# A change to a kernel

A Trainium2 kernel in Tile. Each change is traced through the code before it is run; then its result is given, and at the end why.

## The inputs

From the reference program:

~~~python
D_MODEL = 2048
BATCH = 1
SEQ = 256
DEPTH = 2
N_MIXERS = 4
ROPE_THETA = 500000.0
ROT_FRACTION = 4
NORM_EPS = 1e-6
NEG_INF = -1e30
Q_BLOCK = 128
MOBA_HEADS = D_MODEL // 128
MOBA_HEAD_DIM = 128
MOBA_BLOCK = 256
MOBA_TOPK = 3
MOBA_Q_CHUNK = 32
MLA_HEADS = D_MODEL // 128
MLA_Q_RANK = D_MODEL // 4
MLA_KV_RANK = D_MODEL // 4
MLA_NOPE_DIM = 128
MLA_ROPE_DIM = 64
MLA_V_DIM = 128
SWA_HEADS = D_MODEL // 64
SWA_KV_HEADS = SWA_HEADS // 8
SWA_HEAD_DIM = 64
SWA_WINDOW = 128
DIFF_HEADS = D_MODEL // 256
DIFF_HEAD_DIM = 128
D_FF = ((8 * D_MODEL // 3 + 255) // 256) * 256
CONV_WIDTH = 3
kernel_name = 'hybrid_moba_mla_swa_diff_convffn'
F32 = jnp.float32
~~~

The reference program's inputs, by name, type and shape:

~~~text
x: float32 [1, 256, 2048]
attn_norm: float32 [2, 2048]
ffn_norm: float32 [2, 2048]
moba_wq: float32 [1, 2048, 2048]
moba_wk: float32 [1, 2048, 2048]
moba_wv: float32 [1, 2048, 2048]
moba_gq: float32 [1, 128]
moba_gk: float32 [1, 128]
moba_wo: float32 [1, 2048, 2048]
mla_wq_a: float32 [1, 2048, 512]
mla_g_qa: float32 [1, 512]
mla_wq_b: float32 [1, 512, 3072]
mla_wkv_a: float32 [1, 2048, 576]
mla_g_kva: float32 [1, 512]
mla_wkv_b: float32 [1, 512, 4096]
mla_g_qn: float32 [1, 128]
mla_g_kn: float32 [1, 128]
mla_g_qr: float32 [1, 64]
mla_g_kr: float32 [1, 64]
mla_wo: float32 [1, 2048, 2048]
swa_wq: float32 [0, 2048, 2048]
swa_wk: float32 [0, 2048, 256]
swa_wv: float32 [0, 2048, 256]
swa_gq: float32 [0, 64]
swa_gk: float32 [0, 64]
swa_sinks: float32 [0, 32]
swa_wo: float32 [0, 2048, 2048]
diff_wq: float32 [0, 2048, 2048]
diff_wk: float32 [0, 2048, 2048]
diff_wv: float32 [0, 2048, 2048]
diff_gq: float32 [0, 128]
diff_gk: float32 [0, 128]
diff_lq1: float32 [0, 128]
diff_lk1: float32 [0, 128]
diff_lq2: float32 [0, 128]
diff_lk2: float32 [0, 128]
diff_g_sub: float32 [0, 256]
diff_wo: float32 [0, 2048, 2048]
ffn_w_gate: float32 [2, 2048, 5632]
ffn_w_up: float32 [2, 2048, 5632]
ffn_conv_w: float32 [2, 3, 5632]
ffn_conv_b: float32 [2, 5632]
ffn_w_down: float32 [2, 5632, 2048]
~~~

## The kernel

This version passes the check below. Parts that the changes do not touch are left out, as marked.

~~~python
import math
from contextlib import ExitStack
import numpy as np
import concourse.bass as bass
import concourse.tile as tile
from concourse import mybir
# ... lines 7 to 12 stand in the diff
P = 128
S = 256
D = 2048
NT = S // P
KD = D // P
H = 16
DFF = 5632
NF = DFF // P
EPS = 1e-6
NEG = -1e30
# ... lines 23 to 34 stand in the diff
class Stream:
    def __init__(self, nc, raw_pool, part_pool, units):
        self.nc, self.raw_pool, self.part_pool = nc, raw_pool, part_pool
        self.units = units
        self.pieces = [(u, i, n) for u, (_, k, n) in enumerate(units) for i in range(k)]
        self.raw, self.parts = {}, {}
        self.loaded = self.split_to = 0
    def load(self, upto):
        while self.loaded < min(upto, len(self.units)):
            u = self.loaded
            src, k, n = self.units[u]
            t = self.raw_pool.tile([P, 4 * 512], F32, name="raw")
            self.nc.sync.dma_start(t[:, : k * n], src)
            self.raw[u] = t
            self.loaded += 1
    def begin(self, load_x):
# ... lines 51 to 58 stand in the diff
        self.load(2)
        load_x(8, 12)
        self.load(3)
        load_x(12, 16)
    def split(self, upto):
        while self.split_to < min(upto, len(self.pieces)):
            i = self.split_to
            u, j, n = self.pieces[i]
            self.load(u + AHEAD_UNITS)
            w = self.raw[u][:, j * n : (j + 1) * n]
            hi = self.part_pool.tile([P, 512], F32R, name="whi")
            lo = self.part_pool.tile([P, 512], F32R, name="wlo")
            self.nc.scalar.copy(hi[:, :n], w)
            self.nc.vector.tensor_tensor(
                lo[:, :n], w, hi[:, :n].bitcast(F32), op=ALU.subtract
            )
            self.parts[i] = (hi, lo, n)
            self.split_to += 1
# ... lines 77 to 79 left out
def trunk(ctx: ExitStack, tc: tile.TileContext, a, out):
    nc = tc.nc
    const = ctx.enter_context(tc.tile_pool(name="const", bufs=1))
    keep = ctx.enter_context(tc.tile_pool(name="keep", bufs=1))
    raw_pool = ctx.enter_context(tc.tile_pool(name="raw", bufs=AHEAD_UNITS))
    part_pool = ctx.enter_context(tc.tile_pool(name="parts", bufs=AHEAD_PIECES + 1))
    small = ctx.enter_context(tc.tile_pool(name="small", bufs=4))
    ps_acc = ctx.enter_context(tc.tile_pool(name="ps_acc", bufs=4, space=PSUM))
    ps_tp = ctx.enter_context(tc.tile_pool(name="ps_tp", bufs=2, space=PSUM))
    ps_sc = ctx.enter_context(tc.tile_pool(name="ps_sc", bufs=2, space=PSUM))
    ctx.enter_context(tc.manual_schedule())
    mm = nc.tensor.matmul
    def units_of(name, n=512):
        w = a[name]
        return [(w[u], w.shape[2] // n, n) for u in range(w.shape[0])]
    def grouped(name, per, g):
        return units_of(name)[g * per : (g + 1) * per]
    units = []
    for g in range(4):
        for name in ("moba_wq", "moba_wk", "moba_wv"):
            units += grouped(name, 4, g)
# ... lines 101 to 111 stand in the diff
    units += units_of("ffn_down1")
    ws = Stream(nc, raw_pool, part_pool, units)
    att = ExitStack()
    att_pool = att.enter_context(tc.tile_pool(name="att", bufs=2))
    xT = keep.tile([P, KD, S], F32, name="xT")
# ... lines 117 to 140 stand in the diff
        out=ident, in_=ident, compare_op=ALU.not_equal, fill=1.0, base=0,
        pattern=[[-1, P]], channel_multiplier=1,
    )
    mhalf = const.tile([P, 64], F32, name="mhalf")
    nc.gpsimd.memset(mhalf, -0.5)
    mask = const.tile([P, 3 * P], F32, name="mask")
    nc.gpsimd.memset(mask, 0.0)
    for c in (0, 2):
# ... lines 149 to 152 left out
    quanta = []
    side, ahead = {}, {}
    def at(q, f, *args):
        side.setdefault(q, []).append((f, args))
    def first(q, f, *args):
        ahead.setdefault(q, []).append((f, args))
    def add(f, *args):
        quanta.append((f, args))
        return len(quanta) - 1
    def tok_major(state, lhs, kt, k_last, t_hi, t_lo, n):
        if kt == 0:
            state["acc"] = [ps_acc.tile([P, 512], F32, name="acc") for _ in range(NT)]
        src = lhs()
        for t in range(NT):
            hi = src[:, kt, t * P : (t + 1) * P]
            lo = src[:, kt, S + t * P : S + (t + 1) * P]
# ... lines 169 to 171 left out
            mm(o, lo, t_hi[:, :n], start=False, stop=kt == k_last)
    def feat_major(state, rhs, k0, k_last, t_hi, t_lo, n):
        if k0 == 0:
            state["acc"] = ps_acc.tile([P, 512], F32, name="acc")
        src, o = rhs(), state["acc"]
        for k in range(n // P):
            kt = k0 + k
            w_hi, w_lo = t_hi[:, k * P : (k + 1) * P], t_lo[:, k * P : (k + 1) * P]
            if kt < k_last:
                mm(o, w_hi, src[:, kt, :], start=kt == 0, stop=False)
                mm(o[:, :S], w_lo, src[:, kt, :S], start=False, stop=False)
            else:
                mm(o[:, :S], w_lo, src[:, kt, :S], start=False, stop=False)
                mm(o, w_hi, src[:, kt, :], start=False, stop=True)
    def feat_half(state, rhs, k0, k_last, first, t_hi, t_lo, n, half):
        src = rhs()
        o = state["acc"][:, half * S : (half + 1) * S]
        for k in range(n // P):
            kt = k0 + k
            w_hi, w_lo = t_hi[:, k * P : (k + 1) * P], t_lo[:, k * P : (k + 1) * P]
            mm(o, w_hi, src[:, kt, :S], start=first and k == 0, stop=False, skip_group_check=True)
            mm(o, w_hi, src[:, kt, S:], start=False, stop=False, skip_group_check=True)
            mm(o, w_lo, src[:, kt, :S], start=False, stop=kt == k_last, skip_group_check=True)
    def halves(dst, acc, base=None):
        t = small.tile([P, S], F32, name="half", bufs=2)
        nc.scalar.copy(t, acc[:, S:])
        if base is not None:
            nc.vector.tensor_tensor(t, t, base, op=ALU.add)
        dst = t if dst is None else dst
        nc.vector.tensor_tensor(dst, acc[:, :S], t, op=ALU.add)
        return dst
# ... lines 203 to 228 stand in the diff
            self.rstd_b = spread_rows(self.rstd) if self.spread else None
    def column_rstd(acc, inv_n):
        st = ps_tp.tile([P, 512], F32, name="tp")
        for t in range(NT):
            mm(st[:, t : t + 1], acc[:, t * P : (t + 1) * P], ones, start=True, stop=True)
        ms = small.tile([P, NT], F32, name="ms")
        nc.vector.tensor_scalar(ms, st[:, :NT], inv_n, EPS, op0=ALU.mult, op1=ALU.add)
        r = small.tile([P, NT], F32, name="rstd")
        nc.gpsimd.tensor_tensor(r, ms, mhalf[:, :NT], op=ALU.pow)
        return r
    def spread_rows(r):
        pb = ps_tp.tile([P, 512], F32, name="tp")
        for t in range(NT):
            nc.tensor.transpose(
                pb[:, t * P : (t + 1) * P], r[:, t : t + 1].to_broadcast([P, P]), ident
            )
# ... lines 245 to 263 stand in the diff
            n, dh = self.n, self.dh
            self.x = att_pool.tile([P, NT, n, dh], F32, name="qk", bufs=3)
            self.ss = small.tile([P, NT, n], F32, name="ss")
            for t in range(NT):
                dst = self.x[:, t].rearrange("p n d -> p (n d)")
                src = self.state["acc"][t][:, : n * dh]
                if self.scale is None:
                    nc.scalar.copy(dst, src)
                else:
                    nc.scalar.activation(dst, src, AF.Copy, scale=self.scale()[:, t : t + 1])
        def squares(self, t):
            for i in range(self.n):
                junk = att_pool.tile([P, P], F32, name="junk", bufs=2)
                nc.vector.tensor_tensor_reduce(
                    out=junk[:, : self.dh], in0=self.x[:, t, i], in1=self.x[:, t, i], scale=1.0,
                    scalar=0.0, op0=ALU.mult, op1=ALU.add, accum_out=self.ss[:, t, i : i + 1],
                )
        def rstd(self):
            n = self.n
            ms = small.tile([P, NT * n], F32, name="hms")
            nc.vector.tensor_scalar(
                ms, self.ss.rearrange("p t n -> p (t n)"), 1.0 / self.dh, EPS,
                op0=ALU.mult, op1=ALU.add,
            )
# ... lines 288 to 293 stand in the diff
                nc.vector.scalar_tensor_tensor(
# ... lines 295 to 319 stand in the diff
            for i in range(2):
                for t in range(NT):
                    c = (i0 + i) * P
                    nc.tensor.transpose(
# ... lines 324 to 335 stand in the diff
            self.oT, self.scale, self.rope = oT, scale, rope
        def scores(self):
            sc = ps_sc.tile([P, 512], F32, name="sc")
            qT, kT, i = self.qT(), self.kT(), self.i
            for q0, n, c in ((0, P, 0), (P, S, P)):
                o = sc[:, c : c + n]
                mm(o, qT[:, i, q0 : q0 + P], kT[:, i, :n], start=True, stop=self.rope is None)
                if self.rope is not None:
                    qr, kr = self.rope()
                    mm(o, qr[:, q0 : q0 + P], kr[:, :n], start=False, stop=True)
            self.sc = sc
        def biased(self):
            self.s = att_pool.tile([P, 3 * P], F32, name="s", bufs=3)
            self.st = small.tile([P, 8], F32, name="sst")
            for c, n, k in ((0, P, 0), (P, S, 1)):
                nc.vector.tensor_tensor_reduce(
                    out=self.s[:, c : c + n], in0=self.sc[:, c : c + n], in1=mask[:, c : c + n],
                    scale=1.0, scalar=-3e38, op0=ALU.add, op1=ALU.max,
# ... lines 354 to 370 left out
        def turn(self):
            tp = ps_tp.tile([P, 512], F32, name="tp")
# ... lines 373 to 375 left out
        def turned(self):
            self.pT = att_pool.tile([P, 3 * P], F32, name="pT", bufs=2)
            nc.scalar.copy(self.pT, self.tp[:, : 3 * P])
        def values(self):
            o = ps_sc.tile([P, 512], F32, name="sc")
            v = self.v()
            vs = slice(self.i * P, (self.i + 1) * P)
            mm(o[:, :S], v[:, 0, vs], self.pT[:, :S], start=True, stop=False)
            mm(o[:, P:S], v[:, 1, vs], self.pT[:, S:], start=False, stop=True)
            self.o = o
        def parted(self):
            oT = self.oT()
            hi, lo = oT[:, self.h, :S], oT[:, self.h, S:]
            nc.scalar.copy(hi, self.o[:, :S])
            nc.vector.tensor_tensor(lo, self.o[:, :S], hi.bitcast(F32), op=ALU.subtract)
        def plan(self, q, q_values):
            at(q, self.scores)
# ... lines 393 to 400 stand in the diff
    env = {}
    def moba_tiles(g):
        if g == 0:
            env["oT"] = att_pool.tile([P, H, 2 * S], F32R, name="oT", bufs=1)
        env["qT", g] = att_pool.tile([P, 4, S], F32, name="qT")
        env["kT", g] = att_pool.tile([P, 4, S], F32, name="kT")
        env["v", g] = att_pool.tile([P, NT, 512], F32, name="v")
    def evac_values(state, key, scale):
        for t in range(NT):
            dst, src = env[key][:, t, :], state["acc"][t][:, :512]
            if scale is None:
                nc.scalar.copy(dst, src)
            else:
                nc.scalar.activation(dst, src, AF.Copy, scale=scale()[:, t : t + 1])
    def plan_heads(q, hs, key, step):
        at(q, hs.evac)
        for t in range(NT):
            at(q + step * (1 + t), hs.squares, t)
        at(q + step * 3, hs.rstd)
        for t in range(NT):
            at(q + step * (5 + t), hs.scaled, t)
            at(q + step * (5 + t), hs.rotate, t)
        for i0 in (0, 2):
# ... lines 424 to 431 stand in the diff
            for kt in range(KD):
                q = add(tok_major, state, lambda: n1.h, kt, KD - 1)
                if g == 0 and kind == "q" and kt + 1 < KD:
                    first(q + 1, n1.scaled, kt + 1)
# ... lines 436 to 441 stand in the diff
                at(q, moba_tiles, g)
            if kind == "v":
# ... lines 444 to 450 stand in the diff
            hd = Head(
                4 * g + i, lambda g=g: env["qT", g], lambda g=g: env["kT", g], lambda g=g: env["v", g],
# ... lines 453 to 465 stand in the diff
            states.setdefault(pr, {})
            fresh = pr not in seen
            seen.add(pr)
            def work(t_hi, t_lo, n, j=j, kq=kq, pr=pr, fresh=fresh):
                if fresh:
                    begin(pr)
                feat_half(states[pr], lambda: env["oT"], 4 * kq, KD - 1, fresh, t_hi, t_lo, n, j % 2)
# ... lines 473 to 480 stand in the diff
    n2 = Norm(C_FN, True)
    plan_wo(n2, WO_ORDER)
    ffn = {}
    def open_ffn(layer):
        if layer == 0:
            att.close()
        else:
            att2.close()
        ffn["stack"] = ExitStack()
        ffn["pool"] = ffn["stack"].enter_context(tc.tile_pool(name=f"ffn{layer}", bufs=2))
        ffn["a"] = ffn["pool"].tile([P, NF, 2 * S], F32R, name="a", bufs=1)
        ffn["g"] = [ffn["pool"].tile([P, S + 2], F32, name=f"g{i}", bufs=1) for i in range(2)]
        for g in ffn["g"]:
            nc.vector.memset(g[:, 0:2], 0.0)
    class FTile:
        def __init__(self, layer, j, norm):
            self.layer, self.j, self.norm = layer, j, norm
            self.gate, self.up = {}, {}
# ... lines 499 to 518 left out
        def scaled(self):
            nc.vector.tensor_tensor(self.c, self.c, self.norm.rstd_b, op=ALU.mult)
# ... lines 521 to 523 left out
        def high(self):
            nc.scalar.copy(ffn["a"][:, self.j, :S], self.c)
        def low(self):
            a_ = ffn["a"]
            nc.vector.tensor_tensor(
                a_[:, self.j, S:], self.c, a_[:, self.j, :S].bitcast(F32), op=ALU.subtract
            )
    def plan_gate_up(layer, norm):
        for j in range(NF):
            f = FTile(layer, j, norm)
            for kind, st in (("g", f.gate), ("u", f.up)):
# ... lines 535 to 537 left out
                if kind == "g":
# ... lines 539 to 544 left out
                    at(q + 4, f.scaled)
                else:
                    at(q, f.product)
                    at(q + 1, f.high)
                    at(q + 2, f.low)
    plan_gate_up(0, n2)
    n3 = Norm(C_AN + KD, False)
    def plan_down_feat(norm):
        for j in range(KD):
            st = {}
# ... lines 555 to 563 stand in the diff
    q_start = len(quanta)
    def open_mla():
        nonlocal att_pool
        ffn["stack"].close()
        att_pool = att2.enter_context(tc.tile_pool(name="att2", bufs=2))
# ... lines 569 to 576 stand in the diff
                env["ckv"][:, t, half * KVN : (half + 1) * KVN], state["acc"][t][:, :KVN],
                AF.Copy, scale=n3.rstd[:, t : t + 1],
            )
    def kva_stats():
# ... lines 581 to 587 stand in the diff
                    accum_out=ss[:, t, k : k + 1],
                )
        ms = small.tile([P, NT * 2], F32, name="kvms")
        nc.vector.tensor_scalar(ms, ss.rearrange("p t k -> p (t k)"), EPS, None, op0=ALU.add)
        env["kvr"] = small.tile([P, NT * 2], F32, name="kvr")
        nc.gpsimd.tensor_tensor(env["kvr"], ms, mhalf[:, : NT * 2], op=ALU.pow)
    def kva_scale():
        r = env["kvr"]
        for t in range(NT):
            c = env["ckv"][:, t]
            nc.vector.tensor_scalar(c[:, :512], c[:, :512], r[:, 2 * t : 2 * t + 1], None, op0=ALU.mult)
# ... lines 599 to 602 left out
    def kva_rotate():
        env["krr"] = att_pool.tile([P, NT, 2, 64], F32, name="krr", bufs=1)
        for t in range(NT):
            x = env["ckv"][:, t, 512:]
            ct = tab[:, T_LC + t * 64 : T_LC + (t + 1) * 64]
            st = tab[:, T_LS + t * 64 : T_LS + (t + 1) * 64]
            t1 = att_pool.tile([P, 64], F32, name="kro1", bufs=2)
            t2 = att_pool.tile([P, 64], F32, name="kro2", bufs=2)
# ... lines 611 to 615 left out
    def kva_turn(r):
        tp = ps_tp.tile([P, 512], F32, name="tp")
# ... lines 618 to 622 left out
        hi, lo = env["ckvT"][:, r, :S], env["ckvT"][:, r, S:]
        nc.scalar.activation(hi, tp[:, :S], AF.Copy, scale=g)
        nc.vector.scalar_tensor_tensor(
            lo, tp[:, :S], g, hi.bitcast(F32), op0=ALU.mult, op1=ALU.subtract
        )
    def kr_turn():
        tp = ps_tp.tile([P, 512], F32, name="tp")
        for t in range(NT):
            nc.tensor.transpose(
                tp[:, t * P : (t + 1) * P], env["krr"][:, t].rearrange("p i d -> p (i d)"), ident
            )
# ... lines 634 to 652 stand in the diff
        src = halves(None, state["acc"])
        hi, lo = env["cqT"][:, r, :S], env["cqT"][:, r, S:]
        nc.scalar.activation(hi, src, AF.Copy, scale=g)
        nc.vector.scalar_tensor_tensor(lo, src, g, hi.bitcast(F32), op0=ALU.mult, op1=ALU.subtract)
        if r == 0:
# ... lines 658 to 664 stand in the diff
        st = ps_tp.tile([P, 512], F32, name="tp")
        for t in range(NT):
            mm(st[:, t : t + 1], cq["acc"][:, t * P : (t + 1) * P], ones, start=True, stop=True)
        ms = small.tile([P, NT], F32, name="cms")
        r = n3.rstd
        nc.vector.tensor_scalar(ms, st[:, :NT], 1.0 / 512, None, op0=ALU.mult)
        nc.vector.tensor_tensor(ms, ms, r, op=ALU.mult)
        nc.vector.tensor_tensor(ms, ms, r, op=ALU.mult)
        nc.vector.tensor_scalar(ms, ms, EPS, None, op0=ALU.add)
        f = small.tile([P, NT], F32, name="cf")
        nc.gpsimd.tensor_tensor(f, ms, mhalf[:, :NT], op=ALU.pow)
        cq["scale"] = small.tile([P, NT], F32, name="cscale", bufs=1)
        nc.vector.tensor_tensor(cq["scale"], f, r, op=ALU.mult)
    for r in range(4):
        state = {}
# ... lines 680 to 726 stand in the diff
                4 * g + i, lambda g=g: env["qT", g], lambda g=g: env["kT", g], lambda g=g: env["v", g],
                i, lambda: env["oT"], MLA_SCALE,
# ... lines 729 to 735 stand in the diff
    plan_down_feat(None)
    assert len(quanta) == len(ws.pieces), (len(quanta), len(ws.pieces))
    for f, args in side.pop(-1):
        f(*args)
    for q, (f, args) in enumerate(quanta):
        for g, gargs in ahead.pop(q, []):
            g(*gargs)
        ws.split(q + min(1 + q // 3, AHEAD_PIECES))
        f(*args, *ws.take(q))
        for g, gargs in side.pop(q, []):
            g(*gargs)
    for q in sorted(side):
        for g, gargs in side[q]:
            g(*gargs)
    ffn["stack"].close()
def wo_order(opened):
    order = []
    for lo, hi in ((0, opened), *((j, j + 2) for j in range(opened, KD, 2))):
        if hi - lo > 2:
            for kqs in ((0, 1), (2,), (3,)):
                order += [(j, kq) for j in range(lo, hi) for kq in kqs]
# ... lines 757 to 776 left out
def _columns(v):
    return v.reshape(-1, P).T
def _rotary(rot):
    half = rot // 2
# ... lines 781 to 786 left out
def _layout(i):
# ... lines 788 to 796 left out
    for layer in range(2):
        o[f"ffn_down{layer}"] = _by_feature(f["ffn_w_down"][layer])
    o["mla_wkv_a"] = _by_token(f["mla_wkv_a"][0], KVN)
    o["mla_wq_a"] = _by_feature(f["mla_wq_a"][0])
    wqb = f["mla_wq_b"][0].reshape(512, H, 192)
    o["mla_wqn"] = _by_token(np.ascontiguousarray(wqb[:, :, :128]).reshape(512, -1))
    o["mla_wqr"] = _by_token(np.ascontiguousarray(wqb[:, :, 128:]).reshape(512, -1))
# ... lines 804 to 814 stand in the diff
    o["tab"] = np.ascontiguousarray(np.concatenate([mc, ms, lc, ls], 1).astype(np.float32))
    return o
def kernel(**inputs):
    import concourse.bacc as bacc
    from concourse.bass_utils import run_bass_kernel_spmd
    nc = bacc.Bacc("TRN2", target_bir_lowering=False, num_devices=1)
    arrays, aps = {}, {}
# ... lines 822 to 832 left out
~~~

## The check

Each version is built for the chip and then run in the instruction-level simulator with its race detector on. The run must end, and the outputs must be finite and agree with the reference within bounds. A version can fail by a data race, a semaphore race, a deadlock, NaN or inf, wrong values, a read of memory that it has not written, or a refusal by the build. The simulator fills memory that was never written with NaN and refuses most reads of bytes that still belong to an earlier tile. Tile gives a tile its slot at its first write; tiles of one tag take their slots in the order in which the code first writes them, while other ready work may be reordered; a deadlock over slots is found when the kernel is built.

## Change 1, to the kernel above

~~~diff
--- before.py
+++ after.py
@@ -7,6 +7,7 @@
 from concourse._compat import with_exitstack
 F32 = mybir.dt.float32
 F32R = mybir.dt.float32r
+BF16 = mybir.dt.bfloat16
 AF = mybir.ActivationFunctionType
 ALU = mybir.AluOpType
 PSUM = bass.MemoryType.PSUM
@@ -23,12 +24,13 @@
 MOBA_SCALE = 128 ** -0.5
 MLA_SCALE = 192 ** -0.5
 KVN = 288
-C_AN, C_FN, C_GQA, C_GKVA, C_CW, C_CB = 0, 32, 64, 68, 72, 72 + 6 * NF
+C_AN, C_FN, C_GQA, C_GKVA, C_GQN, C_GKN, C_CW = 0, 32, 64, 68, 72, 73, 74
+C_CB = C_CW + 6 * NF
 C_END = C_CB + 2 * NF
 T_MC, T_MS, T_LC, T_LS = 0, 64, 128, 256
 T_END = 384
-G_Q, G_K, G_QN, G_KN, G_QR, G_KR = 0, 128, 256, 384, 512, 576
-G_END = 640
+G_Q, G_K, G_QR, G_KR = 0, 128, 256, 320
+G_END = 384
 AHEAD_UNITS = 3
 AHEAD_PIECES = 5
 WO_OPEN = 8
@@ -51,8 +53,8 @@
         src, k, n = self.units[0]
         t = self.raw_pool.tile([P, 4 * 512], F32, name="raw")
         for i, step in enumerate(((0, 1), (1, 2), (2, 4), (4, 6))):
+            self.nc.sync.dma_start(t[:, i * n : (i + 1) * n], src[:, i * n : (i + 1) * n])
             load_x(*step)
-            self.nc.sync.dma_start(t[:, i * n : (i + 1) * n], src[:, i * n : (i + 1) * n])
         self.raw[0] = t
         self.loaded = 1
         load_x(6, 8)
@@ -101,11 +103,13 @@
     units += units_of("moba_wo")
     units += units_of("ffn_gu0")
     units += units_of("ffn_down0")
+    units += units_of("mla_wq_a")
+    units += grouped("mla_wqr", 1, 0)
     units += units_of("mla_wkv_a", KVN)
-    units += units_of("mla_wq_a")
-    units += units_of("mla_wqr")
     for g in range(4):
-        for name in ("mla_wkn", "mla_wqn", "mla_wv"):
+        if g == 2:
+            units += grouped("mla_wqr", 1, 1)
+        for name in ("mla_wkn", "mla_wqn", "mla_wv") if g else ("mla_wqn", "mla_wkn", "mla_wv"):
             units += grouped(name, 1, g)
     units += units_of("mla_wo")
     units += units_of("ffn_gu1")
@@ -117,24 +121,29 @@
     par = const.tile([P, C_END], F32, name="par")
     ones = const.tile([P, 1], F32, name="ones")
     nc.gpsimd.memset(ones, 1.0)
+    zeros = const.tile([P, 512], BF16, name="zeros")
+    nc.vector.memset(zeros, 0.0)
+    idle = ps_sc.tile([P, 512], F32, name="sc")
+    for _ in range(9):
+        mm(idle, zeros[:, :P], zeros, start=True, stop=True)
     warm = const.tile([P, 1], F32, name="warm")
     nc.scalar.activation(warm, ones, AF.Square)
     nc.scalar.dma_start(par[:, :C_CW], a["par"][:, :C_CW])
     ws.begin(lambda j0, j1: nc.sync.dma_start(xT[:, j0:j1, :], a["xT"][:, j0:j1, :]))
-    nc.sync.dma_start(par[:, C_CW:], a["par"][:, C_CW:])
     tab = const.tile([P, T_END], F32, name="tab")
-    nc.sync.dma_start(tab, a["tab"])
     gains = const.tile([P, G_END], F32, name="gains")
-    for off, name in (
-        (G_Q, "moba_gq"), (G_K, "moba_gk"), (G_QN, "mla_g_qn"), (G_KN, "mla_g_kn"),
-        (G_QR, "mla_g_qr"), (G_KR, "mla_g_kr"),
-    ):
-        src = a[name]
-        n = src.shape[1]
-        nc.sync.dma_start(
-            gains[:, off : off + n],
-            bass.AP(tensor=src.tensor, offset=src.offset, ap=[[0, P], [1, n]]),
-        )
+    def load_constants():
+        nc.sync.dma_start(par[:, C_CW:], a["par"][:, C_CW:])
+        nc.sync.dma_start(tab, a["tab"])
+        for off, name in (
+            (G_Q, "moba_gq"), (G_K, "moba_gk"), (G_QR, "mla_g_qr"), (G_KR, "mla_g_kr"),
+        ):
+            src = a[name]
+            n = src.shape[1]
+            nc.sync.dma_start(
+                gains[:, off : off + n],
+                bass.AP(tensor=src.tensor, offset=src.offset, ap=[[0, P], [1, n]]),
+            )
     ident = const.tile([P, P], F32, name="ident")
     nc.gpsimd.memset(ident, 0.0)
     nc.gpsimd.affine_select(
@@ -203,26 +212,41 @@
     class Norm:
         def __init__(self, gain_col, spread):
             self.gain_col, self.spread = gain_col, spread
-            self.h = None
-        def scaled(self, j):
+            self.h, self.sq = None, {}
+        def high(self, j):
             if self.h is None:
                 self.h = keep.tile([P, KD, 2 * S], F32R, name="h")
             g = par[:, self.gain_col + j : self.gain_col + j + 1]
-            xj = xT[:, j, :]
+            nc.scalar.activation(self.h[:, j, :S], xT[:, j, :], AF.Copy, scale=g)
+        def low(self, j):
+            g = par[:, self.gain_col + j : self.gain_col + j + 1]
             hi, lo = self.h[:, j, :S], self.h[:, j, S:]
-            nc.scalar.activation(hi, xj, AF.Copy, scale=g)
-            nc.vector.scalar_tensor_tensor(lo, xj, g, hi.bitcast(F32), op0=ALU.mult, op1=ALU.subtract)
+            nc.vector.scalar_tensor_tensor(
+                lo, xT[:, j, :], g, hi.bitcast(F32), op0=ALU.mult, op1=ALU.subtract
+            )
+        def scaled(self, j):
+            self.high(j)
+            self.low(j)
         def square(self, j):
             if j == 0:
                 self.acc = small.tile([P, S], F32, name="nacc", bufs=1)
                 nc.scalar.activation(self.acc, xT[:, j, :], AF.Square)
             else:
-                sq = small.tile([P, S], F32, name="nsq", bufs=2)
-                nc.scalar.activation(sq, xT[:, j, :], AF.Square)
-                nc.vector.tensor_tensor(self.acc, self.acc, sq, op=ALU.add)
-        def part(self, j):
-            self.scaled(j)
+                self.sq[j] = small.tile([P, S], F32, name="nsq", bufs=3)
+                nc.scalar.activation(self.sq[j], xT[:, j, :], AF.Square)
+        def total(self, j):
+            if j:
+                nc.vector.tensor_tensor(self.acc, self.acc, self.sq.pop(j), op=ALU.add)
+        def plan(self, q, j):
+            at(q, self.high, j)
+            at(q, self.square, j)
+            at(q + 1, self.low, j)
+            at(q + 1, self.total, j)
+        def now(self, j):
+            self.high(j)
             self.square(j)
+            self.low(j)
+            self.total(j)
         def sums(self):
             self.rstd = column_rstd(self.acc, 1.0 / D)
         def rows(self):
@@ -245,19 +269,17 @@
         rb = small.tile([P, S], F32, name="rstd_b", bufs=1)
         nc.scalar.copy(rb, pb[:, :S])
         return rb
-    def residual(state, j, norm, half):
+    def residual(state, j, half):
         nc.vector.tensor_tensor(
             xT[:, j, :], xT[:, j, :], state["acc"][:, half * S : (half + 1) * S], op=ALU.add
         )
-        norm.part(j)
-    def residual_halves(state, j, norm):
+    def residual_halves(state, j):
         halves(xT[:, j, :], state["acc"], xT[:, j, :])
-        if norm is not None:
-            norm.part(j)
-        else:
-            nc.sync.dma_start(out[:, j, :], xT[:, j, :])
+    def store(j):
+        nc.sync.dma_start(out[:, j, :], xT[:, j, :])
     class Heads:
-        def __init__(self, state, n_heads, dh, gain, rot, tabs, scale):
+        def __init__(self, state, n_heads, dh, gain, rot, tabs, scale, gain_column=None):
+            self.gain_column = gain_column
             self.state, self.n, self.dh, self.gain = state, n_heads, dh, gain
             self.rot, self.tabs, self.scale = rot, tabs, scale
         def evac(self):
@@ -288,6 +310,13 @@
             self.r = small.tile([P, NT * n], F32, name="hr")
             nc.gpsimd.tensor_tensor(self.r, ms, mhalf[:, : NT * n], op=ALU.pow)
         def scaled(self, t):
+            if self.gain_column is not None:
+                r = self.r[:, t * self.n : (t + 1) * self.n]
+                nc.vector.tensor_tensor(
+                    self.x[:, t], self.x[:, t], r[:, :, None].to_broadcast([P, self.n, self.dh]),
+                    op=ALU.mult,
+                )
+                return
             g = gains[:, self.gain : self.gain + self.dh]
             for i in range(self.n):
                 c = t * self.n + i
@@ -295,25 +324,34 @@
                     self.x[:, t, i], self.x[:, t, i], self.r[:, c : c + 1], g,
                     op0=ALU.mult, op1=ALU.mult,
                 )
-        def rotate(self, t):
+        def scaled_only(self, t, heads):
+            for i in heads:
+                c = t * self.n + i
+                nc.scalar.activation(
+                    self.x[:, t, i], self.x[:, t, i], AF.Copy, scale=self.r[:, c : c + 1]
+                )
+        def rotate(self, t, stages=(0, 1)):
             if not self.rot:
                 return
             n, rot = self.n, self.rot
             hf = rot // 2
-            C, Sn = self.tabs
-            ct = tab[:, C + t * rot : C + (t + 1) * rot]
-            st = tab[:, Sn + t * rot : Sn + (t + 1) * rot]
+            tb, C, Sn = self.tabs
+            ct = tb[:, C + t * rot : C + (t + 1) * rot]
+            st = tb[:, Sn + t * rot : Sn + (t + 1) * rot]
             x = self.x[:, t]
-            t1 = att_pool.tile([P, 16 * 32], F32, name="ro1", bufs=2)
-            t2 = att_pool.tile([P, 16 * 32], F32, name="ro2", bufs=2)
-            t1 = t1[:, : n * rot].rearrange("p (n r) -> p n r", n=n)
-            t2 = t2[:, : n * rot].rearrange("p (n r) -> p n r", n=n)
             def over(s):
                 return s[:, None, :].to_broadcast([P, n, s.shape[1]])
-            nc.vector.tensor_tensor(t1, x[:, :, :rot], over(ct), op=ALU.mult)
-            nc.vector.tensor_tensor(t2[:, :, :hf], x[:, :, hf:rot], over(st[:, :hf]), op=ALU.mult)
-            nc.vector.tensor_tensor(t2[:, :, hf:], x[:, :, :hf], over(st[:, hf:]), op=ALU.mult)
-            nc.vector.tensor_tensor(x[:, :, :rot], t1, t2, op=ALU.add)
+            def part(name):
+                r = att_pool.tile([P, 16 * 32], F32, name=name, bufs=2)
+                return r[:, : n * rot].rearrange("p (n r) -> p n r", n=n)
+            if 0 in stages:
+                t1, t2 = self.rot_parts = part("ro1"), part("ro2")
+                nc.vector.tensor_tensor(t1, x[:, :, :rot], over(ct), op=ALU.mult)
+                nc.vector.tensor_tensor(t2[:, :, :hf], x[:, :, hf:rot], over(st[:, :hf]), op=ALU.mult)
+            if 1 in stages:
+                t1, t2 = self.rot_parts
+                nc.vector.tensor_tensor(t2[:, :, hf:], x[:, :, :hf], over(st[:, hf:]), op=ALU.mult)
+                nc.vector.tensor_tensor(x[:, :, :rot], t1, t2, op=ALU.add)
         def turned(self, dst, pair, i0):
             tp = ps_tp.tile([P, 512], F32, name="tp")
             flat = self.x.rearrange("p t n d -> p t (n d)")
@@ -324,12 +362,13 @@
                         tp[:, (i * NT + t) * P : (i * NT + t + 1) * P], flat[:, t, c : c + P], ident
                     )
             pair["tp"] = tp
-        def turned_out(self, dst, pair, i0, engine):
+        def turned_out(self, dst, pair, i0):
             o = dst[:, i0 : i0 + 2, :].rearrange("p a s -> p (a s)")
-            if engine == "v":
-                nc.vector.tensor_copy(o, pair["tp"])
+            if self.gain_column is None:
+                nc.scalar.copy(o, pair["tp"])
             else:
-                nc.scalar.copy(o, pair["tp"])
+                c = self.gain_column
+                nc.scalar.activation(o, pair["tp"], AF.Copy, scale=par[:, c : c + 1])
     class Head:
         def __init__(self, h, qT, kT, v, i, oT, scale, rope=None):
             self.h, self.qT, self.kT, self.v, self.i = h, qT, kT, v, i
@@ -393,8 +432,8 @@
             at(q, self.biased)
             at(q + 1, self.exps)
             at(q + 2, self.normal)
-            at(q + 4, self.turn)
-            at(q + 4, self.turned)
+            at(q + 5, self.turn)
+            at(q + 5, self.turned)
             at(q_values, self.values)
             at(q_values, self.parted)
     n1 = Norm(C_AN, False)
@@ -424,8 +463,9 @@
             pair = {}
             at(q + step * 9 + i0 // 2, lambda hs=hs, p=pair, i0=i0, key=key: hs.turned(env[key], p, i0))
             at(q + step * 9 + i0 // 2,
-               lambda hs=hs, p=pair, i0=i0, key=key: hs.turned_out(env[key], p, i0, "a"))
+               lambda hs=hs, p=pair, i0=i0, key=key: hs.turned_out(env[key], p, i0))
     at(-1, n1.scaled, 0)
+    at(9, load_constants)
     for g in range(4):
         for kind in "qkv":
             state = {}
@@ -436,6 +476,7 @@
                 if g == 0 and kind == "k" and kt < 12:
                     for j in range(kt * 4 // 3, (kt + 1) * 4 // 3):
                         at(q, n1.square, j)
+                        at(q + 1, n1.total, j)
             if g == 0 and kind == "q":
                 at(q + 13, n1.sums)
             if kind == "q":
@@ -444,7 +485,7 @@
                 at(q, evac_values, state, ("v", g), lambda: n1.rstd)
                 q_v = q
             else:
-                hs = Heads(state, 4, P, G_Q if kind == "q" else G_K, 32, (T_MC, T_MS), lambda: n1.rstd)
+                hs = Heads(state, 4, P, G_Q if kind == "q" else G_K, 32, (tab, T_MC, T_MS), lambda: n1.rstd)
                 plan_heads(q + (0 if g else 14 if kind == "q" else 8), hs, ("qT" if kind == "q" else "kT", g), 1)
                 q_k = q
         for i in range(4):
@@ -453,13 +494,14 @@
                 i, lambda: env["oT"], MOBA_SCALE,
             )
             q0 = q_k + (12 if g else 20) + (2 * i if g == 3 else 3 * i)
-            hd.plan(q0, max(q0 + 6, q_v + 2 + i))
+            hd.plan(q0, max(q0 + 7, q_v + 2 + i))
     def plan_wo(norm, order):
         states = {}
         seen = set()
         def begin(pr):
             states[pr]["acc"] = ps_acc.tile([P, 512], F32, name="acc")
         done = {}
+        ready = []
         last = None
         for j, kq in order:
             pr = j // 2
@@ -473,8 +515,17 @@
             last = add(work)
             done[j] = done.get(j, 0) + 1
             if done[j] == 4 and done.get(j ^ 1, 0) == 4:
-                for i, jj in enumerate((j & ~1, j | 1)):
-                    at(last + i, residual, states[pr], jj, norm, jj % 2)
+                for jj in (j & ~1, j | 1):
+                    at(last, residual, states[pr], jj, jj % 2)
+                    ready.append((last, jj))
+        nxt = 0.0
+        for i, (q, jj) in enumerate(ready):
+            nxt = max(nxt, q + 1)
+            if i < KD - 2:
+                norm.plan(int(nxt), jj)
+                nxt += 2.5
+            else:
+                at(int(nxt) - 1, norm.now, jj)
         at(last + 3, norm.sums)
         at(last + 4, norm.rows)
         return last
@@ -555,9 +606,14 @@
             for kq in range(NF // 4):
                 q = add(lambda t_hi, t_lo, n, st=st, kq=kq: feat_major(
                     st, lambda: ffn["a"], 4 * kq, NF - 1, t_hi, t_lo, n))
-            at(q, residual_halves, st, j, norm)
-        if norm is not None:
-            at(q + 3, norm.sums)
+            at(q, residual_halves, st, j)
+            if norm is None:
+                at(q, store, j)
+            elif j < KD - 1:
+                norm.plan(q + 2, j)
+            else:
+                at(q, norm.now, j)
+                at(q + 3, norm.sums)
         return q
     plan_down_feat(n3)
     att2 = ExitStack()
@@ -569,8 +625,8 @@
         env["ckv"] = att_pool.tile([P, NT, 2 * KVN], F32, name="ckv", bufs=1)
         env["ckvT"] = att_pool.tile([P, 4, 2 * S], F32R, name="ckvT", bufs=1)
         env["cqT"] = att_pool.tile([P, 4, 2 * S], F32R, name="cqT", bufs=1)
-        env["kr"] = [att_pool.tile([P, S], F32, name=f"kr{i}", bufs=1) for i in range(2)]
         env["oT"] = att_pool.tile([P, H, 2 * S], F32R, name="oT", bufs=1)
+        env["qrT"] = att_pool.tile([P, 8, S], F32, name="qrT", bufs=1)
     def kva_evac(state, half):
         for t in range(NT):
             nc.scalar.activation(
@@ -581,7 +637,7 @@
         ss = small.tile([P, NT, 2], F32, name="kvss")
         for t in range(NT):
             for k, (lo, hi) in enumerate(((0, 512), (512, 576))):
-                junk = att_pool.tile([P, 512], F32, name="kvjunk", bufs=1)
+                junk = att_pool.tile([P, 512], F32, name="kvjunk", tag="ro1", bufs=2)
                 nc.vector.tensor_tensor_reduce(
                     out=junk[:, : hi - lo], in0=env["ckv"][:, t, lo:hi], in1=env["ckv"][:, t, lo:hi],
                     scale=1.0 / (hi - lo), scalar=0.0, op0=ALU.mult, op1=ALU.add,
@@ -634,19 +690,6 @@
         for i in range(2):
             nc.gpsimd.memset(env["kr"][i], 0.0)
             nc.vector.tensor_copy(env["kr"][i][i * 64 : (i + 1) * 64, :], tp[i * 64 : (i + 1) * 64, :S])
-    for half in range(2):
-        state = {}
-        for kt in range(KD):
-            q = add(tok_major, state, lambda: n3.h, kt, KD - 1)
-            if half == 0 and kt == 0:
-                at(q, open_mla)
-        at(q, kva_evac, state, half)
-    at(q + 1, kva_stats)
-    at(q + 4, kva_scale)
-    at(q + 5, kva_rotate)
-    for r in range(4):
-        at(q + 6 + r, kva_turn, r)
-    at(q + 10, kr_turn)
     cq = {}
     def cq_part(state, r):
         g = par[:, C_GQA + r : C_GQA + r + 1]
@@ -658,7 +701,7 @@
             cq["acc"] = att_pool.tile([P, S], F32, name="cacc", bufs=1)
             nc.scalar.activation(cq["acc"], src, AF.Square)
         else:
-            sq = small.tile([P, S], F32, name="nsq", bufs=2)
+            sq = small.tile([P, S], F32, name="nsq", bufs=3)
             nc.scalar.activation(sq, src, AF.Square)
             nc.vector.tensor_tensor(cq["acc"], cq["acc"], sq, op=ALU.add)
     def cq_sums():
@@ -680,47 +723,80 @@
         for kq in range(4):
             q = add(lambda t_hi, t_lo, n, st=state, kq=kq: feat_major(
                 st, lambda: n3.h, 4 * kq, KD - 1, t_hi, t_lo, n))
+            if r == 0 and kq == 0:
+                at(q, open_mla)
         at(q, cq_part, state, r)
     at(q + 2, cq_sums)
-    def open_room():
-        env["room"] = keep.tile([P, 32, S], F32, name="room", tag="h")
-        env["qrT"] = env["room"][:, 0:8]
-    at(q, open_room)
-    for u in range(2):
+    def gained_tables():
+        gt = env["gtab"] = att_pool.tile([P, 2 * NT, 64], F32, name="gtab", bufs=1)
+        g = gains[:, G_QR : G_QR + 64]
+        def over(s):
+            return s[:, None, :].to_broadcast([P, NT, s.shape[1]])
+        tc_ = tab[:, T_LC : T_LC + NT * 64].rearrange("p (t r) -> p t r", t=NT)
+        ts_ = tab[:, T_LS : T_LS + NT * 64].rearrange("p (t r) -> p t r", t=NT)
+        nc.vector.tensor_tensor(gt[:, :NT], tc_, over(g), op=ALU.mult)
+        nc.vector.tensor_tensor(gt[:, NT:, :32], ts_[:, :, :32], over(g[:, 32:]), op=ALU.mult)
+        nc.vector.tensor_tensor(gt[:, NT:, 32:], ts_[:, :, 32:], over(g[:, :32]), op=ALU.mult)
+    at(q_start + 20, gained_tables)
+    def rotary_queries(u, step):
         state = {}
         for kt in range(4):
             q = add(tok_major, state, lambda: env["cqT"], kt, 3)
-        hs = Heads(state, 8, 64, G_QR, 64, (T_LC, T_LS), lambda: cq["scale"])
+        hs = Heads(state, 8, 64, None, 64, None, lambda: cq["scale"])
+        def rotate(t, stage):
+            hs.tabs = (env["gtab"].rearrange("p a r -> p (a r)"), 0, NT * 64)
+            hs.rotate(t, (stage,))
         at(q, hs.evac)
         for t in range(NT):
-            at(q + 1 + t, hs.squares, t)
-        at(q + 2, hs.rstd)
-        for t in range(NT):
-            at(q + 4 + t, hs.scaled, t)
-            at(q + 5 + t, hs.rotate, t)
+            at(q + step * (1 + t), hs.squares, t)
+        at(q + step * 3, hs.rstd)
+        for t in range(NT):
+            for half in range(2):
+                at(q + step * (6 + 2 * t + half), hs.scaled_only, t, range(4 * half, 4 * half + 4))
+            at(q + step * (8 + 2 * t), rotate, t, 0)
+            at(q + step * (9 + 2 * t), rotate, t, 1)
         for i0 in (0, 2):
             pair = {}
-            at(q + 8 + i0 // 2, lambda hs=hs, p=pair, i0=i0, u=u: hs.turned(None, p, i0))
-            at(q + 8 + i0 // 2, lambda hs=hs, p=pair, i0=i0, u=u: hs.turned_out(
-                env["qrT"][:, 4 * u : 4 * u + 4], p, i0, "a"))
+            at(q + step * 14 + i0 // 2, lambda p=pair, i0=i0: hs.turned(None, p, i0))
+            at(q + step * 14 + i0 // 2, lambda p=pair, i0=i0: hs.turned_out(
+                env["qrT"][:, 4 * u : 4 * u + 4], p, i0))
+    rotary_queries(0, 2)
+    for half in range(2):
+        state = {}
+        for kt in range(KD):
+            q = add(tok_major, state, lambda: n3.h, kt, KD - 1)
+        at(q, kva_evac, state, half)
+    def open_room():
+        env["room"] = keep.tile([P, 32, S], F32, name="room", tag="h")
+        env["kr"] = [env["room"][:, 28 + i] for i in range(2)]
+    at(q, open_room)
+    at(q + 1, kva_stats)
+    at(q + 4, kva_scale)
+    at(q + 5, kva_rotate)
+    for r in range(4):
+        at(q + 6 + r, kva_turn, r)
+    at(q + 10, kr_turn)
     def mla_tiles(g):
         i = 4 * (g % 2)
-        env["qT", g] = env["room"][:, 8 + i : 12 + i]
-        env["kT", g] = env["room"][:, 16 + i : 20 + i]
-        env["v", g] = env["room"][:, 24 + i : 28 + i].rearrange("p (t c) s -> p t (c s)", t=NT)
+        env["qT", g] = env["room"][:, i : 4 + i]
+        env["kT", g] = env["room"][:, 8 + i : 12 + i]
+        i = 4 * (g % 3)
+        env["v", g] = env["room"][:, 16 + i : 20 + i].rearrange("p (t c) s -> p t (c s)", t=NT)
     for g in range(4):
-        for kind in "kqv":
+        if g == 2:
+            rotary_queries(1, 1)
+        for kind in "kqv" if g else "qkv":
             state = {}
             for kt in range(4):
                 q = add(tok_major, state, lambda kind=kind: env["cqT" if kind == "q" else "ckvT"], kt, 3)
-            if kind == "k":
+            if kind == ("k" if g else "q"):
                 at(q, mla_tiles, g)
             if kind == "v":
                 at(q, evac_values, state, ("v", g), None)
             else:
                 q_q = q
-                hs = Heads(state, 4, P, G_QN if kind == "q" else G_KN, 0, None,
-                           (lambda: cq["scale"]) if kind == "q" else None)
+                hs = Heads(state, 4, P, None, 0, None, (lambda: cq["scale"]) if kind == "q" else None,
+                           C_GQN if kind == "q" else C_GKN)
                 plan_heads(q, hs, ("qT" if kind == "q" else "kT", g), 1)
         for i in range(4):
             hd = Head(
@@ -729,7 +805,7 @@
                 rope=lambda h=4 * g + i: (env["qrT"][:, h // 2, :], env["kr"][h % 2]),
             )
             q0 = q_q + 11 + 3 * i
-            hd.plan(q0, q0 + 6)
+            hd.plan(q0, q0 + 7)
     n4 = Norm(C_FN + KD, True)
     plan_wo(n4, WO_ORDER2)
     plan_gate_up(1, n4)
@@ -804,11 +880,12 @@
     wkvb = f["mla_wkv_b"][0].reshape(512, H, 256)
     o["mla_wkn"] = _by_token(np.ascontiguousarray(wkvb[:, :, :128]).reshape(512, -1))
     o["mla_wv"] = _by_token(np.ascontiguousarray(wkvb[:, :, 128:]).reshape(512, -1))
-    for n in ("moba_gq", "moba_gk", "mla_g_qn", "mla_g_kn", "mla_g_qr", "mla_g_kr"):
+    for n in ("moba_gq", "moba_gk", "mla_g_qr", "mla_g_kr"):
         o[n] = f[n]
     o["par"] = np.ascontiguousarray(np.concatenate(
         [_columns(f["attn_norm"].reshape(-1)), _columns(f["ffn_norm"].reshape(-1)),
          _columns(f["mla_g_qa"][0]), _columns(f["mla_g_kva"][0]),
+         _columns(f["mla_g_qn"][0]), _columns(f["mla_g_kn"][0]),
          _columns(f["ffn_conv_w"].reshape(-1)), _columns(f["ffn_conv_b"].reshape(-1))], 1))
     mc, ms = _rotary(32)
     lc, ls = _rotary(64)
~~~

### Trace

1. The diff in order.
 - BF16 is added. Columns C_GQN=72 and C_GKN=73 join `par`, C_CW becomes 74 and G_END becomes 384.
 - `begin` issues each weight piece before its x piece.
 - The MLA unit order becomes wq_a, wqr unit 0, wkv_a, then g=0 as wqn, wkn, wv, with wqr unit 1 at g=2.
 - `zeros`, `idle` (tag "sc") and nine matmuls are added; `load_constants` moves to quantum 9.
 - Norm splits into high, low, square and total, with "nsq" at 3 bufs. `store`, Heads gain columns, `scaled_only` and a staged `rotate` are new.
 - Head.turn moves to q+5. n1 totals move to q+1. plan_wo is paced.
 - kr moves into "room", qrT into att2, "kvjunk" shares tag "ro1". The kva block moves after wq_a and `rotary_queries(0, 2)`; `gtab` is new; v rotates by g % 3.

2. Constants. `par[:, :C_CW]` now carries columns 0 to 73, and the host concatenation puts gqn and gkn right after gkva, so 72 and 73 match. The conv columns, `tab` and `gains` arrive at quantum 9. The first head reads follow evac at quantum 29, and the conv columns serve the later FFN. The writes come first in code. Closed.

3. Idle matmuls. `mm(idle, zeros[:, :P], zeros, start=True, stop=True)` has 128 stationary columns, 512 moving columns, fp32 output in 2 KiB, one bank. `nc.vector.memset(zeros, 0.0)` writes the operand first. `idle` takes one of two "sc" slots and its last use is the ninth matmul, so the slot is free afterwards. Legal and harmless.

4. n1 statistics. Do all sixteen squares reach `acc` before `sums`? Kind "q" of g=0 uses quanta 0 to 15, and after that loop `at(q + 13, n1.sums)` appends to side[28]. Kind "k" uses quanta 16 to 31.
 - First trip: kt=0, j=0, square at 16, total at 17.
 - Middle trip: kt=5, range(6, 8), squares at 21, totals at 22.
 - Last trip: kt=11, range(14, 16), squares at 27, totals at 28.

 `side.setdefault(q, []).append((f, args))` keeps append order, and `sums` was appended to side[28] during kind "q", before these totals. At quantum 28, `column_rstd(self.acc, 1.0 / D)` is therefore issued before total(14) and total(15). It sums 14 of 16 feature tiles, so rstd is too large by about sqrt(16/14), near 7%. The q and k heads are normalised afterwards, which nearly cancels it, but `evac_values(..., lambda: n1.rstd)` does not. This is a finite value fault, met on every schedule.

5. nsq slots in that loop. At kt=2, two squares are made (j=2 and 3), and total(1) was appended to that quantum's list earlier. At most two are live against three slots. No deadlock here.

6. plan_wo pacing, with opened=8 as an example, because the order constants are not printed. Pairs finish at relative quanta 25, 27, 29, 31, 39, 47, 55 and 63. Plans fall at 26, 28, 31, 33, 36, 38, 41, 43, 46, 48, 51, 53, 56 and 58; the last two j use `now` at 63; sums come at 66. The next gate quanta begin at 64, after h is complete. Acceptable under that example.

7. MLA opening. Let q_start=0. The wq_a quanta are 0 to 15; open_mla runs after quantum 0; cq_part(3) runs after quantum 15. rotary_queries(0, 2) takes 16 to 19 and reads cqT, already written. cq_sums is at 17, before evac at 19. `gtab` is written at 20, before rotate at 35. The qrT evacuations run at 47 and 48. Order holds.

8. The moved kva block. Two halves of 16 trips take quanta 20 to 51, so K=51 is the final `q`. Its side work is: stats at K+1, scale at K+4, rotate at K+5, `at(q + 6 + r, kva_turn, r)` at K+6 to K+9, and kr_turn at K+10. Formerly 24 quanta of wq_a and wqr stood between kva and the first ckvT reader. What stands there now?

9. For g=0 the kinds are "qkv", four trips each. Kind "q" takes K+1 to K+4 and reads cqT. Kind "k" takes K+5 to K+8 and reads `env["ckvT"]` through `src[:, kt, ...]`. The driver runs `f(*args, *ws.take(q))` before `side.pop(q, [])`.
 - Trip kt=0: quantum K+5 reads row 0; kva_turn(0) writes it after quantum K+6.
 - Trip kt=1: quantum K+6 reads row 1; its write comes after K+7.
 - Trip kt=3: quantum K+8 reads row 3; its write comes after K+9.

 Every k trip reads its row before the printed producer is issued. The only printed writes to ckvT are the hi and lo lines of `kva_turn`. The lines left out there (618 to 622) sit inside that same function, so they cannot move its call earlier. `ahead` entries printed for MLA: none.

10. Can dependency tracking repair this? The read is traced first, so no earlier write exists for it to wait on; the later write would be ordered after the read. Under `tc.manual_schedule()` the code order stands. ckvT has bufs=1 and takes its slot at its first write, so at K+5 the tile holds no data of its own. The matmul takes never-written bytes or another tile's bytes.

11. Room slots. kr is views 28 and 29, v views 16 to 27, k 8 to 15, q 0 to 7: 30 of 32 used. open_room runs at K after the last n3.h read. Group g+2 writes kT about 29 quanta after q_q of g, and the last scores of g are at q_q+20. kr_turn at K+10 precedes the first scores at K+19. rotary_queries(1, 1) finishes qrT at R+15, and g=2 scores start at R+19. These close.

12. Space in att2, in bytes. Printed tiles: ckv 4608, ckvT 8192, cqT 8192, oT 32768, qrT 8192, krr 1024, kro 1024, ro1 and ro2 8192, qk 12288, junk 1024, s 4608, pT 3072, cacc 1024, gtab 1024, together 95232. The other pools: const about 8112, keep 49152, raw 24576, parts 24576, large small-pool tiles 7168, tiny ones near 2048, together about 115632. The total is near 210864 against about 212992 (208 KiB), the usable size the Trainium skill's SBUF page gives. It is tight, and tiles in lines left out could exceed it; the printed lines do not show a refusal.

13. Weighing. Two faults are certain: the n1 sum misses two tiles (finite, silent, seen only at the comparison), and the g=0 key projection reads ckvT before anything writes it. The second stops the run at the read, before any output is compared. The forecast is a failure by a read of unwritten tile memory, with the tight space and NaN as lesser alternatives.

Verdict before the run: it reads memory that it has not written, or goes out of bounds (chance of passing: 4 in 100).

### Result

The version read memory that it had not written, or went out of bounds.

~~~text
RuntimeError: Attempt to read data for sbuf tensor ckvT_11891 (id: 2191) accessed memory that's potentially conflicting with
  - a_4365 (line 542, id: 840)
~~~

## Trying a fix

Steps 9 and 10 found it: `ckvT_11891` (id 2191) is read before `kva_turn` writes it, on bytes last held by `a_4365` (id 840). Each row needs its turn one quantum before its reader. Step 4's `sums`, two totals short, is mended too.

~~~diff
--- before.py
+++ after.py
@@ -479,5 +479,5 @@
                         at(q + 1, n1.total, j)
             if g == 0 and kind == "q":
-                at(q + 13, n1.sums)
+                at(q + 14, n1.sums)
             if kind == "q":
                 at(q, moba_tiles, g)
@@ -775,5 +775,5 @@
     at(q + 5, kva_rotate)
     for r in range(4):
-        at(q + 6 + r, kva_turn, r)
+        at(q + 4 + r, kva_turn, r)
     at(q + 10, kr_turn)
     def mla_tiles(g):
~~~

Row r is now written after quantum K+4+r and read in K+5+r. At K+4 the list holds `kva_scale` before the first turn, so the turns read scaled data. `n1.sums` lands in side[29], after the totals at 28 and ahead of the evacuation appended later to that list. No tile is added, so space stays as built. The remaining risk is a later fault that the stopped run hid, for instance in the left-out orders of the output projection. Chance of passing: 84 in 100.

The patched version passed the check.

The run confirms both offsets together: the check passes, though nothing ran on a chip. The patch cures both faults by issuing the writes before their readers. Neither hunk ran alone, so the moved `n1.sums` is not proven by itself. It gives up slack: `kva_scale` and the first turn now share a side list, and `n1.sums` stands in the same list as the first evacuation that uses its rstd.

## Why change 1 failed

The deciding rule is the driver's: `f(*args, *ws.take(q))` runs before that quantum's side list, so a side-list producer of what a quantum's matmuls read has to stand in the list of an earlier quantum. An `ahead` entry of the same quantum would also be early enough, since that list runs before `f`. Before the change the same offsets met this, because 24 quanta of `mla_wq_a` and `mla_wqr` stood between.

For step 4 the rule is append order: within one side list, a reader appended first runs first.

A chip would be harmed too (not run): by the code's order, the key matmuls would consume leftover bytes.

The trace in hindsight. The forecast was right, and step 9 decided it. One number is false: step 11 says "about 29 quanta after q_q of g"; for kT the distance is 33 (q_q at K+8 for g=0, and the g=2 key turn at K+41). Its conclusion against q_q+20 still holds. Step 6 took opened=8 as an example; `WO_OPEN = 8` stands in the diff, but how `WO_ORDER` and `WO_ORDER2` are made is not printed, so it remained an assumption. Step 12 rested on an estimate for tiny tiles; the run reached execution, so no space refusal occurred. The second fault, step 4, is real by the code, but no run showed it by itself: the first run stopped at the read of `ckvT`, and the patched version mends both.

To carry over. When a change moves a producer block later or removes the work between it and its consumer, recompute every fixed quantum offset of its side work against the first trip that reads the result, counting that side work runs after its quantum's matmuls. Within one side list, count the order of appending too.
